# A change to a kernel

A Trainium2 kernel in raw Bass. Each change is traced through the code before it is run; then its result is given, and at the end why.

## The inputs

From the reference program:

~~~python
D_MODEL = 1024
BATCH = 1
SEQ = 1024
DEPTH = 1
N_HEADS_ATTN = 8
N_KV_GROUPS = 2
HEADS_PER_GROUP = N_HEADS_ATTN // N_KV_GROUPS
HEAD_DIM = 64
ATTN_WIDTH = N_HEADS_ATTN * HEAD_DIM
KV_WIDTH = N_KV_GROUPS * HEAD_DIM
CMP_BLOCK = 32
CMP_STRIDE = 16
CMP_HIDDEN = 2 * HEAD_DIM
SEL_BLOCK = 64
N_SEL = 16
WINDOW = 512
SEL_QCHUNK = 32
WIN_QBLOCK = 128
ROPE_THETA = 10000.0
FORCE_SCORE = 1.0e4
MASK_VALUE = -1.0e30
SSM_WIDTH = 256
SSM_GROUP = 16
SSM_GROUPS = SSM_WIDTH // SSM_GROUP
SSM_STATE = 64
DT_MIN = 0.001
DT_MAX = 0.1
NORM_EPS = 1e-6
N_BRANCHES = 2
IN_SPLITS = (ATTN_WIDTH, 6 * KV_WIDTH, 3 * N_HEADS_ATTN, ATTN_WIDTH,
             SSM_WIDTH, SSM_WIDTH, N_BRANCHES * D_MODEL)
IN_WIDTH = sum(IN_SPLITS)
IN_OFFSETS = tuple(int(v) for v in np.cumsum(IN_SPLITS)[:-1])
kernel_name = "hybrid_nsa_s5_gated_block"
~~~

The reference program's inputs, by name, type and shape:

~~~text
x: float32 [1, 1024, 1024]
c: float32 [1, 1024]
w_ada: float32 [1, 1024, 3072]
b_ada: float32 [1, 3072]
norm_gain: float32 [1, 1024]
w_in: float32 [1, 1024, 4376]
pe_cmp_k: float32 [1, 32, 64]
w_cmp_k1: float32 [1, 2048, 128]
b_cmp_k1: float32 [1, 128]
w_cmp_k2: float32 [1, 128, 64]
pe_cmp_v: float32 [1, 32, 64]
w_cmp_v1: float32 [1, 2048, 128]
b_cmp_v1: float32 [1, 128]
w_cmp_v2: float32 [1, 128, 64]
lam_re: float32 [1, 16, 64]
lam_im: float32 [1, 16, 64]
log_dt: float32 [1, 16]
b_re: float32 [1, 16, 64, 16]
b_im: float32 [1, 16, 64, 16]
c_re: float32 [1, 16, 16, 64]
c_im: float32 [1, 16, 16, 64]
d_skip: float32 [1, 256]
w_glu: float32 [1, 256, 512]
w_proj_attn: float32 [1, 512, 1024]
w_proj_ssm: float32 [1, 256, 1024]
w_out: float32 [1, 1024, 1024]
final_gain: float32 [1024]
~~~

## The kernel

This version passes the check below. Parts that the changes do not touch are left out, as marked.

~~~python
import math
import numpy as np
import concourse.bass as bass
from concourse import mybir
P = 128
SEQ = 1024
D_MODEL = 1024
KT = D_MODEL // P
ST = SEQ // P
HALF = 512
NC_HALF = SEQ // HALF
HEADS, GROUPS, HD = 8, 2, 64
HPG = HEADS // GROUPS
CMP_BLOCK, CMP_STRIDE = 32, 16
NCMP = (SEQ - CMP_BLOCK) // CMP_STRIDE + 1
PAIRS = CMP_BLOCK // 2
CMP_HIDDEN = 2 * HD
WIN_TILES = 512 // P
EPS = 1e-6
MASK = -1.0e30
# ... lines 21 to 28 left out
COL_Q, COL_KV, COL_GATE, COL_U, COL_ZS, COL_MA, COL_MS = 0, 512, 1280, 1816, 2072, 2328, 3352
# ... lines 30 to 33 left out
VW = HD + 2
CHUNKS = [(COL_U, 256), (COL_ZS, 256), (COL_Q, 256), (COL_Q + 256, 256), (COL_KV, 256),
          (COL_GATE, 280), (COL_GATE + 280, 256), (COL_KV + 256, 256), (COL_KV + 512, 256)]
U_, ZS_, Q0_, Q1_, KC_, Z0_, Z1_, KS_, KW_ = range(9)
CW = 280
R_H = 16544
R_K = R_H + 65536
R_V = R_K + 32768
R_Q = R_V + 8448
R_Z = R_Q + 16384
R_O = R_Z + 16384
R_W = R_O + 8192
R_C = R_W + 5 * CW * 4 * KT
def shape_tables():
# ... lines 48 to 52 left out
    rope = np.concatenate([cos, cos, -sin, sin], axis=1)
# ... lines 54 to 58 left out
    cmp_q = np.where((CMP_STRIDE * n + CMP_BLOCK - 1 <= q) & (n < NCMP), 0.0, MASK).astype(f32)
    ramp = np.zeros((1, 160), f32)
    ramp[0, 0:NCH] = np.arange(NCH) - 1
    ramp[0, NCH:NCH + 16] = np.arange(16)
    aug = np.zeros((P, 4), f32)
# ... lines 64 to 70 stand in the diff
    def mark(self, ins):
        self.n += 1
        ins.then_inc(self.sem, 1)
    def wait(self):
        self.eng.wait_ge(self.sem, self.n)
    def link(self, ins):
        self.mark(ins)
        self.wait()
def head_units():
    units = []
# ... lines 81 to 86 left out
    for c in range(NC_HALF):
        order = range(4) if c == 0 else (3, 0, 1, 2, 4, 5, 6, 7)
        for j in order:
            q0, q1 = max(P * j, HALF * c), min(P * (j + WIN_TILES + 1), HALF * (c + 1))
# ... lines 91 to 101 stand in the diff
    closes = {u: k for k, u in enumerate(sorted(last_of.values()))}
    pending = []
    for e in range(HEADS * nu + LAG + 3):
# ... lines 105 to 108 left out
        if 0 <= v < HEADS * nu:
            plan.append(("V", v))
            if v % nu in closes:
                pending.append((e + 2, 6 * (v // nu) + closes[v % nu]))
# ... lines 113 to 128 stand in the diff
          pe_cmp_v, w_cmp_v1, b_cmp_v1, w_cmp_v2, lam_re, lam_im, log_dt, b_re, b_im,
          c_re, c_im, d_skip, w_glu, w_proj_attn, w_proj_ssm, w_out, final_gain,
          t_rope, t_ident, t_masks, t_cmpq, t_cmpt, t_ramp, t_aug, out, stop_after=None):
    F, R, B = mybir.dt.float32, mybir.dt.float32r, mybir.dt.bfloat16
    ALU, ACT, AX = mybir.AluOpType, mybir.ActivationFunctionType, mybir.AxisListType
    def at(name, shape, dt, offset):
        return nc.alloc_sbuf_tensor_at(name, shape, dt, offset=offset)
    def f(ap):
        return ap.bitcast(F)
    ada = at("ada", [P, KT, 2048], F, R_H)
    ht_hi = at("ht_hi", [P, KT, SEQ], R, R_H)
    ht_lo = at("ht_lo", [P, KT, SEQ], R, R_H + 32768)
    xs = at("xs", [P, ST, D_MODEL], F, R_K)
# ... lines 142 to 148 stand in the diff
    wraw = at("wraw", [P, KT, CW], F, R_W)
    whi = [at(f"whi{s}", [P, KT, CW], R, R_W + KT * CW * 4 * (1 + s)) for s in range(2)]
    wlo = [at(f"wlo{s}", [P, KT, CW], R, R_W + KT * CW * 4 * (3 + s)) for s in range(2)]
    junk = at("junk", [P, D_MODEL], F, R_W + KT * CW * 4 * 4)
    mrow = at("mrow", [1, 2 * D_MODEL], F, R_W + KT * CW * 4 * 2)
    top = [R_C]
    def const(name, shape, dt, size=4):
        n = size * int(np.prod(shape[1:]))
# ... lines 157 to 176 stand in the diff
    modc = const("modc", [P, 2 * KT], F)
    gcol = const("gcol", [P, KT], F)
    g1 = const("g1", [P, KT], F)
# ... lines 180 to 191 left out
    sm = const("sm", [P, 12, SSM_T], F)
    ramp = const("ramp", [P, 160], F)
    dcol = const("dcol", [SC, SG], F)
# ... lines 195 to 201 stand in the diff
    bbar = [at(f"bbar{r}", [P, SSM_T, SC], F, R_V + 3072 + 512 * r) for r in range(2)]
    pw = at("pw", [P, 6, SSM_T, 9], F, R_V + 4096)
    cp = [at(f"cp{r}", [P, SSM_T, 9, SC], F, R_K + 4608 * r) for r in range(2)]
# ... lines 205 to 225 left out
    hid = [at(f"hid{r}", [P, GROUPS * NCMP], F, R_V + 512 * r) for r in range(2)]
    w2 = [at(f"w2_{r}", [P, HD], F, R_V + 1024 + 256 * r) for r in range(2)]
    w2d = at("w2d", [P, 2, HD], F, R_V + 1536)
    pec = [at(f"pec{r}", [P, PAIRS], F, R_V + 2048 + 64 * r) for r in range(2)]
# ... lines 230 to 243 stand in the diff
    at_lo = at("at_lo", [P, 4, SEQ], R, R_Q)
    so_hi = at("so_hi", [P, 2, SEQ], R, R_V)
    so_lo = at("so_lo", [P, 2, SEQ], R, R_O)
    draw = [at(f"draw{s}", [P, NW, P], F, R_W + NW * 512 * s) for s in range(2)]
    dhi = [at(f"dhi{s}", [P, NW, P], R, R_W + NW * 512 * (2 + s)) for s in range(2)]
    dlo = [at(f"dlo{s}", [P, NW, P], R, R_W + NW * 512 * (4 + s)) for s in range(2)]
# ... lines 250 to 256 stand in the diff
    mhi = [at(f"mhi{s}", [P, KT, P], R, R_W + 4096 * s) for s in range(2)]
    mlo = [at(f"mlo{s}", [P, KT, P], R, R_W + 8192 + 4096 * s) for s in range(2)]
    xr = [at(f"xr{s}", [P, D_MODEL], F, R_W + 16384 + 4096 * s) for s in range(2)]
# ... lines 260 to 265 left out
    bank = [nc.alloc_psum_tensor(f"bank{i}", [P, HALF], F) for i in range(2)]
    slc_max = nc.alloc_psum_tensor("slc_max", [P, SEQ], F)
    win_max = nc.alloc_psum_tensor("win_max", [P, SEQ], F)
    bank += [slc_max[:, 0:HALF], slc_max[:, HALF:SEQ], win_max[:, 0:HALF], win_max[:, HALF:SEQ]]
    bank += [nc.alloc_psum_tensor(f"bank{i}", [P, HALF], F) for i in (6, 7)]
    bank = [b[:, :] for b in bank]
# ... lines 272 to 275 left out
    units, plan, b7_after = attention_plan()
    NU = len(units)
# ... lines 278 to 287 left out
    s_whi, s_wlo = sem("s_whi"), sem("s_wlo")
    s_unit = sem("s_unit")
    s_evd, s_eva = sem("s_evd"), sem("s_eva")
# ... lines 291 to 294 left out
    def once(name):
        if name not in s_one:
            s_one[name] = sem("s_" + name)
        return s_one[name]
    unit_list = [(w, i) for w in range(9) for i in range(4 if w == ZS_ else ST)]
    unit_no = {u: n for n, u in enumerate(unit_list)}
# ... lines 301 to 307 stand in the diff
        w, i = unit_list[n]
        if w == U_:
            return bank[i // 2][:, (i % 2) * 256:(i % 2) * 256 + 256]
        return bank[4 + (n - ST) % 4]
# ... lines 312 to 317 left out
    with nc.Block() as block:
        @block.sync
        def _(sp):
# ... lines 321 to 329 left out
            for w, (c0, n) in enumerate(CHUNKS):
                if w >= 1:
                    sp.wait_ge(s_whi, w)
                    sp.wait_ge(s_wlo, w)
# ... lines 334 to 338 left out
                if w == Z1_:
# ... lines 340 to 345 left out
                    for r, (b, pe, b1) in enumerate(((w_cmp_k2, pe_cmp_k, b_cmp_k1),
                                                     (w_cmp_v2, pe_cmp_v, b_cmp_v1))):
                        sp.dma_start(w2[r][:, :], b[0]).then_inc(once("cmpw"), 16)
# ... lines 349 to 358 left out
            for n in range(2 * KT):
                nb, gate, proj, kp = slot_parts(n)
                if n < 2:
                    sp.wait_ge(once("norm"), 4 * HEADS)
# ... lines 363 to 375 left out
            sp.dma_start(gbias[:, :], b_ada[0:1, 2048:3072].to_broadcast([P, D_MODEL])).then_inc(once("gbias"), 16)
# ... lines 377 to 391 left out
        def _(pool):
            ch = Chain(pool, s_ch_p)
# ... lines 394 to 400 stand in the diff
            ch.link(tt(z_re, lr[:, :], dt_[:, :], ALU.mult))
            ch.link(tt(ph, li[:, :], dt_[:, :], ALU.mult))
# ... lines 403 to 414 left out
            tt(mag, z_re.unsqueeze(2).to_broadcast(J), jr, ALU.mult).then_inc(once("pw_arg"), 1)
# ... lines 416 to 430 left out
            tt(ci, ci, ta, ALU.subtract).then_inc(once("den"), 1)
# ... lines 432 to 483 left out
            tt(etmp[:, :, :], etmp[:, :, :], etmp2[:, :, :], ALU.subtract).then_inc(once("eang"), 1)
# ... lines 485 to 488 left out
            for n in range(4):
                nb, cc = divmod(n, 2)
# ... lines 491 to 499 stand in the diff
                tt(v, v, zs[:, :, P * b:P * b + P], ALU.mult).then_inc(once("az"), 1)
            for n in range(2 * KT):
                k, hf = divmod(n, 2)
                dst = gacc[:, HALF * hf:HALF * hf + HALF]
                if n > 0:
                    ch.wait()
# ... lines 506 to 516 left out
            ins.then_inc(once("gacc"), 1)
        @block.scalar
        def _(act):
            ch = Chain(act, s_ch_a)
            def a(o, i, fn=ACT.Copy, **kw):
                return nc.scalar.activation(o, i, fn, **kw)
# ... lines 523 to 528 left out
            act.dma_start(cqload[:, :, :], t_cmpq.rearrange("(i p) n -> p i n", p=P)).then_inc(s_small, 16)
            act.dma_start(ctload[:, :], t_cmpt).then_inc(s_small, 16)
            act.dma_start(rope[:, :, :, :], t_rope.rearrange("(i p) (a d) -> p i a d", p=P, a=2)).then_inc(s_small, 16)
            act.dma_start(aug[:, :], t_aug).then_inc(s_small, 16)
            SMALL = 16 * 8
            for gp in range(2):
# ... lines 535 to 538 left out
                act.dma_start(dt_[half, :], log_dt[0].rearrange("(t g) -> g t", g=2)[gp:gp + 1, :]
                              .to_broadcast([SS, SSM_T]), **sl).then_inc(s_ssmp, 16)
# ... lines 541 to 543 left out
            act.dma_start(ramp[:, :], t_ramp.to_broadcast([P, 160])).then_inc(s_ssmp, 16)
            act.dma_start(dcol[:, :], d_skip[0].rearrange("(g c) -> c g", g=SG), **sl).then_inc(s_ssmp, 16)
            for r, src in enumerate((C_RE, C_IM)):
                for t in range(SSM_T):
                    act.dma_start(cld[r][SC * t:SC * t + SC, :].rearrange("c (g s) -> c g s", g=2),
                                  src[2 * t:2 * t + 2].rearrange("g c s -> c g s")).then_inc(once("cld"), 16)
# ... lines 550 to 552 left out
            a(dt_[:, :], dt_[:, :], ACT.Exp).then_inc(once("dt"), 1)
# ... lines 554 to 569 left out
            a(pw[:, 1, :, :], pw[:, 1, :, :], ACT.Exp).then_inc(once("pw_fn"), 1)
# ... lines 571 to 575 left out
            def split_w(w):
# ... lines 577 to 580 left out
                a(whi[w % 2][:, :, 0:n], wraw[:, :, 0:n]).then_inc(s_whi, 1)
# ... lines 582 to 642 left out
            def kc_values(i):
                n = unit_no[(KC_, i)]
                act.wait_ge(s_evd, read_count(reads_d, n + 1))
                if i >= 4:
                    act.wait_ge(s_tr, first["kc"] + 4)
                src = unit_bank(n)[:, P:2 * P].rearrange("p (g d) -> p g d", g=GROUPS)
                a(catc[i % 4][:, 1, :, :, :], src.unsqueeze(2).to_broadcast([P, GROUPS, 2, HD])).then_inc(s_eva, 1)
# ... lines 650 to 667 left out
            for w in (Z0_, Z1_):
                for i in range(ST):
                    n = unit_no[(w, i)]
                    act.wait_ge(s_unit, n + 1)
                    if w == Z0_:
                        act.wait_ge(s_evd, read_count(reads_d, n + 1))
# ... lines 674 to 677 left out
                    a(zs[:, i, c0:c0 + 256], unit_bank(n)[:, o:o + 256], ACT.Silu).then_inc(s_eva, 1)
                if w == Z0_:
                    split_w(7)
                    for r in range(2):
                        act.wait_ge(once("hid"), r + 1)
# ... lines 683 to 687 left out
            act.wait_ge(s_evd, read_count(reads_d, unit_no[(Z1_, 0)]))
            a(gates[:, :, :], gates[:, :, :], ACT.Sigmoid).then_inc(once("gates"), 1)
            for b, w in enumerate((KS_, KW_)):
# ... lines 691 to 701 stand in the diff
                    a(kcat[m % 2][:, :, 0, :], rt1[:, 0:P].rearrange("p (g d) -> p g d", g=GROUPS))\
                        .then_inc(once("khi"), 1)
                    bk = fill(first["ks"] + m)
# ... lines 705 to 711 stand in the diff
                        act.wait_ge(once("qrot"), 2 * ST)
                    if h >= 1:
                        act.wait_ge(once("qt"), 2 * h)
# ... lines 715 to 736 stand in the diff
                    br, cc, j = units[e % NU][0:3]
                    if e % NU + 1 == NU or units[e % NU + 1][0:2] != (br, cc):
                        n = 6 * (e // NU) + 2 * br + cc
                        act.wait_ge(once("pv"), e + 1)
                        if n >= 2:
                            act.wait_ge(once("ot"), n - 1)
                        a(osb[n % 2][:, :], bank[6][0:HD + 1, :]).then_inc(once("osb"), 1)
            def split_d(n):
                rows = KT + (4 if n % 2 == 0 else 2)
# ... lines 746 to 748 left out
                a(dhi[n % 2][:, 0:rows, :], draw[n % 2][:, 0:rows, :]).then_inc(once("dhi"), 1)
            act.wait_ge(once("norm"), 4 * HEADS)
# ... lines 751 to 771 left out
            for k in range(KT):
# ... lines 773 to 776 left out
                if k == 0:
                    split_m = lambda i: a(mhi[i % 2][:, :, :], mt[:, :, P * i:P * i + P]).then_inc(once("mhi"), 1)
# ... lines 779 to 791 left out
        def _(dve):
            ch = Chain(dve, s_ch_d)
            V = nc.vector
            def tt(o, a, b, op):
                return V.tensor_tensor(o, a, b, op)
            dve.wait_ge(s_small, 16 * 8)
            V.tensor_copy(identb[:, :], ident[:, :]).then_inc(once("identb"), 1)
            V.tensor_copy(maskb[:, :, :], mload[:, :, :]).then_inc(s_masks, 1)
            V.tensor_copy(cmpq[:, :, :], cqload[:, :, :]).then_inc(s_masks, 1)
            V.tensor_copy(cmpt[:, :], ctload[:, :]).then_inc(s_masks, 1)
            V.memset(one11[0:1, 0:1], 1.0).then_inc(once("one11"), 1)
            dve.wait_ge(s_sq, ST)
            V.tensor_scalar(ss[:, :], ss[:, :], 1.0 / D_MODEL, EPS, ALU.mult, ALU.add).then_inc(s_var, 1)
# ... lines 805 to 823 left out
            def h_lo(k):
                dve.wait_ge(s_hhi, k + 1)
                tt(ht_lo[:, k, :], xt[:, k, :], f(ht_hi[:, k, :]), ALU.subtract).then_inc(s_hlo, 1)
            def split_w(w):
                n = CHUNKS[w][1]
                dve.wait_ge(s_whi, w + 1)
                tt(wlo[w % 2][:, :, 0:n], wraw[:, :, 0:n], f(whi[w % 2][:, :, 0:n]), ALU.subtract).then_inc(s_wlo, 1)
# ... lines 831 to 835 left out
                    h_lo(k - 1)
            h_lo(KT - 1)
# ... lines 838 to 844 stand in the diff
                a2 = rt2[:, 0:width].rearrange("p (h a d) -> p h a d", h=hn, a=2)
                shp = [P, hn, 2, HD // 2]
# ... lines 847 to 853 stand in the diff
                    dve.wait_ge(s_unit, n + 1)
                    if w == Q0_ and i == 0:
# ... lines 856 to 860 left out
                    dve.wait_ge(s_evd, read_count(reads_d, n + 1))
                    dst = qa[:, 2 * (w - Q0_):2 * (w - Q0_) + 2, i, :]
                    ch.wait()
# ... lines 864 to 869 left out
            def states():
# ... lines 871 to 883 left out
                ch.wait()
# ... lines 885 to 896 left out
            def kc_keys(i):
# ... lines 898 to 901 left out
                if i >= 1:
                    dve.wait_ge(once("kcat"), i)
# ... lines 904 to 906 left out
                dve.wait_ge(s_evd, read_count(reads_d, n + 1))
# ... lines 908 to 910 left out
                ch.wait()
                tt(catc[i % 4][:, 0, :, :, :],
                   rt1[:, 0:P].rearrange("p (g d) -> p g d", g=GROUPS).unsqueeze(2).to_broadcast(shp),
                   rt2[:, 0:P].rearrange("p (g d) -> p g d", g=GROUPS).unsqueeze(2).to_broadcast(shp),
                   ALU.add).then_inc(once("kcat"), 1)
            def next_rows(hf):
                for q in range(4):
# ... lines 918 to 921 left out
                    lo = hf * HALF
# ... lines 923 to 938 left out
            for i in range(ST):
                n = unit_no[(Z0_, i)]
                dve.wait_ge(s_unit, n + 1)
                V.tensor_copy(gates[:, i, :], unit_bank(n)[:, 0:NGATE]).then_inc(s_evd, 1)
# ... lines 943 to 947 left out
            V.tensor_copy(w2d[:, :, :], w2[0][:, :].unsqueeze(1).to_broadcast([P, 2, HD])).then_inc(once("w2d"), 1)
            ch.mark(V.memset(f(k1c[:, :, :]), 0.0))
            ch.link(V.memset(f(k2c[:, :, :]), 0.0))
# ... lines 951 to 970 stand in the diff
                for i in range(ST):
# ... lines 972 to 983 stand in the diff
                    tt(kc_[:, :, 1, :], rt1[:, 0:P].rearrange("p (g d) -> p g d", g=GROUPS),
                       f(kc_[:, :, 0, :]), ALU.subtract).then_inc(once("klo"), 1)
                    fl = first["ks"] + m
                    dve.wait_ge(s_tr, fl + 1)
                    dve.wait_ge(once("k1"), m + 1)
                    V.tensor_copy(k2[b][0:HD, :, P * i:P * i + P],
# ... lines 990 to 998 stand in the diff
                        dve.wait_ge(once("mt"), 2 * h)
                    v = qa[:, h // 2, :, HD * (h % 2):HD * (h % 2) + HD]
# ... lines 1001 to 1006 stand in the diff
                    m = mx[h % 2]
                    dve.wait_ge(once("ms"), n + 1)
# ... lines 1009 to 1013 left out
                    if i == ST - 1:
# ... lines 1015 to 1019 left out
                        tt(q2v[:, :, :, 1], mneg[:, :, :], f(mneg_hi[:, :, :]), ALU.subtract).then_inc(once("mcat"), 1)
                        dve.wait_ge(once("mcat"), h + 1)
                elif step[0] == "N":
                    n = step[1]
                    h, r = divmod(n, 6)
                    br, cc = divmod(r, 2)
# ... lines 1026 to 1034 left out
                    if br == 0:
                        tt(dst, o3[:, :, 0:HD], wb, ALU.mult).then_inc(once("b7"), 1)
                        dve.wait_ge(once("b7"), b7_after[step])
                    else:
                        tt(otmp[:, :, :], o3[:, :, 0:HD], wb, ALU.mult).then_inc(once("b7"), 1)
                        dve.wait_ge(once("b7"), b7_after[step])
                        tt(dst, dst, otmp[:, :, :], ALU.add).then_inc(once("norm"), 1)
                        dve.wait_ge(once("norm"), 4 * h + r - 1)
            def split_d(n):
                rows = KT + (4 if n % 2 == 0 else 2)
# ... lines 1045 to 1047 left out
            for r in range(2):
                dve.wait_ge(once("sohi"), r + 1)
                tt(so_lo[:, r, :], so[:, r, :], f(so_hi[:, r, :]), ALU.subtract).then_inc(once("sosplit"), 1)
            split_d(0)
            for n in range(8):
# ... lines 1053 to 1055 left out
                tt(at_lo[:, b, hf * HALF:(hf + 1) * HALF], bank[n],
                   f(at_hi[:, b, hf * HALF:(hf + 1) * HALF]), ALU.subtract).then_inc(once("atlo"), 1)
# ... lines 1058 to 1074 left out
            for k in range(KT):
                dve.wait_ge(once("ohi"), k + 1)
                tt(olo[:, k, :], oraw[:, k, :], f(ohi[:, k, :]), ALU.subtract).then_inc(once("olo"), 1)
# ... lines 1078 to 1111 left out
        def _(pe):
            T = nc.tensor
            def mm(o, l, r, start, stop, **kw):
                return T.matmul(o, l, r, start=start, stop=stop, **kw)
            def tr(o, i, rows=P):
                return T.transpose(o, i, ident[0:rows, 0:rows])
# ... lines 1118 to 1183 left out
            def project(w, tiles=range(ST)):
                pe.wait_ge(s_whi, w + 1)
                pe.wait_ge(s_wlo, w + 1)
                wh, wl = whi[w % 2], wlo[w % 2]
                for i in tiles:
# ... lines 1189 to 1195 left out
                    else:
                        width, ts = CHUNKS[w][1], slice(P * i, P * i + P)
# ... lines 1198 to 1283 left out
            for hf in range(2):
                pe.wait_ge(once("kcat"), 4 * (hf + 1))
                pe.wait_ge(s_eva, read_count(reads_a, unit_no[(KC_, 4 * hf + 3)] + 1))
# ... lines 1287 to 1298 left out
            for r in range(2):
# ... lines 1300 to 1303 left out
                ins.then_inc(once("hid"), 1)
# ... lines 1305 to 1307 left out
            pe.wait_ge(once("hbias"), 2)
            pe.wait_ge(once("w2d"), 1)
            pe.wait_ge(once("hidev"), 1)
# ... lines 1311 to 1319 stand in the diff
                pe.wait_ge(s_whi, w + 1)
                pe.wait_ge(s_wlo, w + 1)
                wh, wl = whi[w % 2], wlo[w % 2]
                for i in range(ST + 1):
# ... lines 1324 to 1330 left out
                    if i >= 1:
# ... lines 1332 to 1335 left out
                        for g in range(GROUPS):
                            ins = tr(bank[n % 2][:, P * g:P * g + P],
                                     f(kcat[m % 2][:, g, :, :]).rearrange("p a d -> p (a d)"))
# ... lines 1339 to 1346 stand in the diff
            pe.wait_ge(s_eva, read_count(reads_a, len(unit_list)))
            pe.wait_ge(s_evd, read_count(reads_d, len(unit_list)))
# ... lines 1349 to 1364 stand in the diff
                    n, g = ST * h + i, h // HPG
                    if i == 0:
                        pe.wait_ge(once("b7"), q1_ready)
                    lhs = q1[h % 2][:, P * i:P * i + P]
# ... lines 1369 to 1373 left out
                    mm(slc_max[:, P * i:P * i + P], identb[:, :], maskb[:, 0, :], False, True).then_inc(once("ms"), 1)
# ... lines 1375 to 1378 left out
                    for s0 in range(0, cnt, 4):
                        s1 = min(s0 + 4, cnt)
                        mm(win_max[:, P * s0:P * s1], lhs, k1[1][:, g, P * (j0 + s0):P * (j0 + s1)], True, False)
# ... lines 1382 to 1400 stand in the diff
                    h, u = divmod(e, NU)
                    g = h // HPG
                    br, cc, j, lo, hi_, dg, bd = units[u]
                    if u == 0:
# ... lines 1405 to 1417 stand in the diff
                        ins = mm(o[:, n - P:n], maskb[:, 1, :], identb[:, :], False, True)
                    ins.then_inc(once("score"), 1)
                elif step[0] == "V":
# ... lines 1421 to 1423 left out
                    br, cc, j, lo, hi_, dg, bd = units[u]
                    is_first = u == 0 or units[u - 1][0:2] != (br, cc)
                    is_last = u == NU - 1 or units[u + 1][0:2] != (br, cc)
# ... lines 1427 to 1437 stand in the diff
                    pe.wait_ge(once("b7"), b7)
                    for q in range(4):
                        ins = tr(bank[7][:, VW * q:VW * q + HD + 1], osb[n % 2][:, P * q:P * q + P], HD + 1)
                    ins.then_inc(once("ot"), 1)
                    b7 += 1
            pe.wait_ge(once("b7"), b7)
            pe.wait_ge(once("az"), 4)
            pe.wait_ge(once("mwr"), ST * HEADS)
# ... lines 1446 to 1451 left out
            for nb in range(KT):
                for kind in range(2):
                    n = 2 * nb + kind
                    wh, wl = dhi[n % 2], dlo[n % 2]
# ... lines 1456 to 1475 left out
            pe.wait_ge(once("gacc"), 1)
# ... lines 1477 to 1513 left out
~~~

## The check

Each version is built for the chip and then run in the instruction-level simulator with its race detector on. The run must end, and the outputs must be finite and agree with the reference within bounds. A version can fail by a data race, a semaphore race, a deadlock, NaN or inf, wrong values, a read of memory that it has not written, or a refusal by the build. The simulator fills memory that was never written with NaN and refuses most reads of bytes that still belong to an earlier tile.

## Change 1, to the kernel above

~~~diff
--- before.py
+++ after.py
@@ -64,7 +64,7 @@
     for b in range(3):
         aug[HD + 2 * b:HD + 2 * b + 2, b] = 1.0
     return {"t_rope": rope, "t_ident": ident, "t_masks": np.concatenate([causal, band], 1),
-            "t_cmpq": cmp_q, "t_cmpt": np.ascontiguousarray(cmp_q.T), "t_ramp": ramp, "t_aug": aug}
+            "t_cmpq": cmp_q, "t_cmpt": np.concatenate([cmp_q.T, cmp_q.T], 0), "t_ramp": ramp, "t_aug": aug}
 class Chain:
     def __init__(self, eng, sem):
         self.eng, self.sem, self.n = eng, sem, 0
@@ -91,11 +91,12 @@
             last = j + WIN_TILES
             units.append((2, c, j, q0, q1, P * j >= HALF * c, HALF * c <= P * last < HALF * (c + 1)))
     return units
+LAG = 3
 def attention_plan():
     units = head_units()
     nu = len(units)
-    LAG = 2
-    plan = [("MQ", 0)] + [("MX", 0, i) for i in range(ST)] + [("MM", 0)]
+    plan = [("PQ", 0), ("MQ", 0, 0), ("MQ", 0, 1)] + [("MX", 0, i) for i in range(ST)]
+    plan += [("MM", 0, 0), ("MM", 0, 1), ("PQ", 1)]
     last_of = {}
     for u, t in enumerate(units):
         last_of[(t[0], t[1])] = u
@@ -113,16 +114,18 @@
         while pending and (pending[0][0] <= e or e == HEADS * nu + LAG + 2):
             plan.append(("N", pending.pop(0)[1]))
         if h + 1 < HEADS and e < HEADS * nu:
-            if u == 1:
-                plan.append(("MQ", h + 1))
-            if u >= 3 and (u - 3) % 2 == 0 and (u - 3) // 2 < ST:
-                plan.append(("MX", h + 1, (u - 3) // 2))
-            if u == 21:
-                plan.append(("MM", h + 1))
+            if u in (1, 2):
+                plan.append(("MQ", h + 1, u - 1))
+            if u >= 4 and (u - 4) % 2 == 0 and (u - 4) // 2 < ST:
+                plan.append(("MX", h + 1, (u - 4) // 2))
+            if u in (22, 24):
+                plan.append(("MM", h + 1, (u - 22) // 2))
+            if u == 24 and h + 2 < HEADS:
+                plan.append(("PQ", h + 2))
     assert not pending
     b7_after, n = {}, 0
     for step in plan:
-        n += {"MQ": 2, "MM": 2, "N": 1}.get(step[0], 0)
+        n += step[0] in ("MQ", "MM", "N")
         b7_after[step] = n
     return units, plan, b7_after
 def build(nc, x, c, w_ada, b_ada, norm_gain, w_in, pe_cmp_k, w_cmp_k1, b_cmp_k1, w_cmp_k2,
@@ -142,7 +145,8 @@
     xt = at("xt", [P, KT, SEQ], F, R_Q)
     k1 = [at(f"k1_{b}", [P, GROUPS, SEQ], R, R_K + 16384 * (b - 1)) for b in (1, 2)]
     k2 = [at(f"k2_{b}", [P, GROUPS, SEQ], R, R_K + 16384 * (b - 1) + 8192) for b in (1, 2)]
-    vv = [at(f"vv_{b}", [P, ST, GROUPS, VW], F, R_V + 4224 * (b - 1)) for b in (1, 2)]
+    vhi = [at(f"vhi_{b}", [P, ST, GROUPS, VW], R, R_V + 4224 * (b - 1)) for b in (1, 2)]
+    vlo = [at(f"vlo_{b}", [P, ST, GROUPS, HD], R, R_W + 4096 * (b - 1)) for b in (1, 2)]
     qa = at("qa", [P, 4, ST, P], F, R_Q)
     zs = at("zs", [P, ST, 512], F, R_Z)
     so = at("so", [P, 2, SEQ], F, R_O)
@@ -157,20 +161,22 @@
         t = at(name, shape, dt, top[0])
         top[0] += (n + 31) // 32 * 32
         return t
+    rope = const("rope", [P, ST, 2, HD], F)
+    rt1 = const("rt1", [P, 256], F)
+    rt2 = const("rt2", [P, 256], F)
+    kcat = [const(f"kcat{s}", [P, GROUPS, 2, HD], R) for s in range(2)]
+    r_used = top[0]
     ident = const("ident", [P, P], F)
     identb = const("identb", [P, P], B, 2)
     maskb = const("maskb", [P, 2, P], B, 2)
     cmpq = const("cmpq", [P, ST, 64], B, 2)
-    cmpt = const("cmpt", [64, SEQ], B, 2)
-    rope = const("rope", [P, ST, 2, HD], F)
+    cmpt = const("cmpt", [P, SEQ], B, 2)
     gates = const("gates", [P, ST, NGATE], F)
     aug = const("aug", [P, 4], F)
-    k1c = const("k1c", [P, GROUPS, 64], R)
-    k2c = const("k2c", [P, GROUPS, 64], R)
-    vc = const("vc", [64, GROUPS, VW], F)
-    rt1 = const("rt1", [P, 256], F)
-    rt2 = const("rt2", [P, 256], F)
-    kcat = [const(f"kcat{s}", [P, GROUPS, 2, HD], R) for s in range(2)]
+    k1c = const("k1c", [P, GROUPS, 2, 64], R)
+    k2c = const("k2c", [P, GROUPS, 2, 64], R)
+    vchi = const("vchi", [P, GROUPS, VW], R)
+    vclo = const("vclo", [P, GROUPS, VW], R)
     ccol = const("ccol", [P, KT], F)
     scol = const("scol", [P, KT], F)
     bcol = const("bcol", [P, 2 * KT], F)
@@ -195,7 +201,7 @@
     assert top[0] <= nc.sbuf_usable_end, top[0]
     mload = at("mload", [P, 2, P], F, R_O)
     cqload = at("cqload", [P, ST, 64], F, R_O + 1024)
-    ctload = at("ctload", [64, SEQ], F, R_O + 3072)
+    ctload = at("ctload", [P, SEQ], F, R_O + 3072)
     cld = [at(f"cld{r}", [P, P], F, R_V + 512 * r) for r in range(2)]
     ct = [at(f"ct{r}", [P, SSM_T, SC], F, R_V + 1024 + 512 * r) for r in range(2)]
     bb = [at(f"bb{r}", [P, SSM_T, SC], F, R_V + 2048 + 512 * r) for r in range(2)]
@@ -230,14 +236,19 @@
     b1c = [at(f"b1c{r}", [P, 1], F, R_V + 2176 + 32 * r) for r in range(2)]
     hb = at("hb", [P, 2], F, R_V + 2240)
     kch = at("kch", [P, GROUPS * NCMP], R, R_V + 2304)
-    q1 = [at(f"q1_{s}", [P, SEQ], R, R_W + 4096 * s) for s in range(2)]
-    q2 = [at(f"q2_{s}", [P, SEQ], R, R_W + 8192 + 4096 * s) for s in range(2)]
-    qc1 = at("qc1", [P, ST, 2, HD], R, R_W + 16384)
-    qc2 = at("qc2", [P, ST, P], F, R_W + 20480)
-    NPT = 6
-    pt = [at(f"pt{s}", [P, HALF], F, R_W + 24576 + 2048 * s) for s in range(NPT)]
-    osb = [at(f"osb{s}", [HD + 1, HALF], F, R_W + 36864 + 2048 * s) for s in range(2)]
-    otmp = at("otmp", [P, 4, HD], F, R_W + 40960)
+    r_c = R_W + 8192
+    q1 = [at(f"q1_{s}", [P, SEQ], R, r_c + 4096 * s) for s in range(2)]
+    q2 = [at(f"q2_{s}", [P, SEQ], R, r_c + 8192 + 4096 * s) for s in range(2)]
+    qc1 = at("qc1", [P, ST, 2, HD], R, r_c + 16384)
+    NQ2 = HD + 6
+    qc2 = at("qc2", [P, ST, NQ2], F, r_c + 20480)
+    NPT = 4
+    pt = [at(f"pt{s}", [P, HALF], F, r_c + 22720 + 2048 * s) for s in range(NPT)]
+    plo = [at(f"plo{s}", [P, HALF], R, r_c + 22720 + 2048 * s) for s in range(NPT)]
+    phi = [at(f"phi{s}", [P, HALF], R, r_c + 30912 + 2048 * s) for s in range(NPT)]
+    osb = [at(f"osb{s}", [HD + 1, HALF], F, r_c + 39104 + 2048 * s) for s in range(2)]
+    otmp = at("otmp", [P, 4, HD], F, r_c + 43200)
+    assert r_c + 43200 + 1024 <= r_used
     NW = 12
     mt = at("mt", [P, KT, SEQ], F, R_K)
     at_hi = at("at_hi", [P, 4, SEQ], R, R_Z)
@@ -250,7 +261,7 @@
     dsig = at("dsig", [P, HALF], F, R_W + NW * 512 * 6)
     dtm = at("dtm", [P, HALF], F, R_W + NW * 512 * 6 + 2048)
     gstage = at("gstage", [P, HALF], F, R_W + NW * 512 * 6 + 4096)
-    gacc = at("gacc", [P, D_MODEL], F, R_C + 512 + 256 + 512)
+    gacc = at("gacc", [P, D_MODEL], F, R_C)
     ohi = at("ohi", [P, KT, D_MODEL], R, R_H)
     olo = at("olo", [P, KT, D_MODEL], R, R_H + 32768)
     oraw = at("oraw", [P, KT, D_MODEL], F, R_Q)
@@ -301,7 +312,7 @@
     reads_d = {U_: False, ZS_: False, Q0_: True, Q1_: True, KC_: True, Z0_: True, Z1_: False,
                KS_: True, KW_: True}
     reads_a = {U_: True, ZS_: True, Q0_: False, Q1_: False, KC_: True, Z0_: True, Z1_: True,
-               KS_: True, KW_: True}
+               KS_: False, KW_: False}
     def read_count(table, n):
         return sum(1 for w, _ in unit_list[:n] if table[w])
     def unit_bank(n):
@@ -394,7 +405,8 @@
             def tt(o, a, b, op):
                 return nc.gpsimd.tensor_tensor(o, a, b, op)
             nc.gpsimd.memset(onesq[:, :], 1.0).then_inc(once("vc0"), 1)
-            nc.gpsimd.memset(vc[:, :, :], 0.0).then_inc(once("vc0"), 1)
+            nc.gpsimd.memset(f(vchi[:, :, :]), 0.0).then_inc(once("vc0"), 1)
+            nc.gpsimd.memset(f(vclo[:, :, :]), 0.0).then_inc(once("vc0"), 1)
             z_re, ph, fr, ta, tb, nr, cr, ci, den, tc = (sm[:, i, :] for i in range(10))
             pool.wait_ge(s_ssmp, 16 * 12)
             pool.wait_ge(once("dt"), 1)
@@ -491,9 +503,17 @@
                 pool.wait_ge(once("glusig"), n + 1)
                 v = so[:, nb, cc * HALF:(cc + 1) * HALF]
                 tt(v, v, sg[:, :], ALU.mult).then_inc(once("glugate"), 1)
-            for h in range(HEADS):
-                pool.wait_ge(once("qhi"), h + 1)
-                nc.gpsimd.tensor_copy(qc1[:, :, 1, :], f(qc1[:, :, 0, :])).then_inc(once("qdup"), 1)
+            for step in plan:
+                if step[0] == "PQ":
+                    pool.wait_ge(once("qhi"), step[1] + 1)
+                    nc.gpsimd.tensor_copy(qc1[:, :, 1, :], f(qc1[:, :, 0, :])).then_inc(once("qdup"), 1)
+                elif step[0] == "S":
+                    e = step[1]
+                    n = units[e % NU][4] - units[e % NU][3]
+                    pool.wait_ge(once("exp"), e + 1)
+                    if e >= NPT:
+                        pool.wait_ge(once("pv"), e - NPT + 1)
+                    nc.gpsimd.tensor_copy(phi[e % NPT][:, 0:n], pt[e % NPT][:, 0:n]).then_inc(once("phi"), 1)
             for b in range(4):
                 pool.wait_ge(once("norm"), 8 * (b + 1))
                 v = qa[:, b, :, :]
@@ -691,11 +711,6 @@
                 for i in range(ST):
                     n = unit_no[(w, i)]
                     m = ST * b + i
-                    act.wait_ge(s_evd, read_count(reads_d, n + 1))
-                    if m == 0:
-                        act.wait_ge(once("cmpdone"), 1)
-                    a(vv[b][:, i, :, 0:HD], unit_bank(n)[:, P:2 * P].rearrange("p (g d) -> p g d", g=GROUPS))\
-                        .then_inc(s_eva, 1)
                     act.wait_ge(once("krot"), m + 1)
                     if m >= 2:
                         act.wait_ge(s_tr, first["ks"] + m - 1)
@@ -705,7 +720,7 @@
                     a(k1[b][:, :, P * i:P * i + P], bk[:, 0:2 * P].rearrange("p (g s) -> p g s", g=GROUPS))\
                         .then_inc(once("k1"), 1)
             for step in plan:
-                if step[0] == "MQ":
+                if step[0] == "PQ":
                     h = step[1]
                     if h == 0:
                         act.wait_ge(s_unit, len(unit_list))
@@ -715,22 +730,21 @@
                         act.wait_ge(once("qlo"), h)
                     v = qa[:, h // 2, :, HD * (h % 2):HD * (h % 2) + HD]
                     a(qc1[:, :, 0, :], v, scale=1.0 / math.sqrt(HD)).then_inc(once("qhi"), 1)
-                    for hf in range(2):
-                        act.wait_ge(once("qt"), 2 * h + hf + 1)
-                        a(q1[h % 2][:, hf * HALF:(hf + 1) * HALF], bank[7]).then_inc(once("b7"), 1)
+                elif step[0] == "MQ":
+                    h, hf = step[1:]
+                    act.wait_ge(once("qt"), 2 * h + hf + 1)
+                    a(q1[h % 2][:, hf * HALF:(hf + 1) * HALF], bank[7]).then_inc(once("b7"), 1)
                 elif step[0] == "MM":
-                    h = step[1]
-                    for hf in range(2):
-                        act.wait_ge(once("mt"), 2 * h + hf + 1)
-                        a(q2[h % 2][:, hf * HALF:(hf + 1) * HALF], bank[7]).then_inc(once("b7"), 1)
+                    h, hf = step[1:]
+                    act.wait_ge(once("mt"), 2 * h + hf + 1)
+                    a(q2[h % 2][0:NQ2, hf * HALF:(hf + 1) * HALF], bank[7][0:NQ2, :]).then_inc(once("b7"), 1)
                 elif step[0] == "S":
                     e = step[1]
                     br, cc, j, lo, hi_, dg, bd = units[e % NU]
-                    rows = 64 if br == 0 else P
                     act.wait_ge(once("score"), e + 1)
                     if e >= NPT:
                         act.wait_ge(once("pv"), e - NPT + 1)
-                    a(pt[e % NPT][0:rows, 0:hi_ - lo], bank[e % 2][0:rows, 0:hi_ - lo], ACT.Exp)\
+                    a(pt[e % NPT][:, 0:hi_ - lo], bank[e % 2][:, 0:hi_ - lo], ACT.Exp)\
                         .then_inc(once("exp"), 1)
                 elif step[0] == "V":
                     e = step[1]
@@ -838,7 +852,7 @@
             split_w(1)
             split_w(2)
             split_w(3)
-            def rotate(src, i, width):
+            def rotate(src, i, width, last_read=True):
                 hn = width // HD
                 v = src[:, 0:width].rearrange("p (h a d) -> p h a d", h=hn, a=2)
                 a1 = rt1[:, 0:width].rearrange("p (h a d) -> p h a d", h=hn, a=2)
@@ -847,7 +861,11 @@
                 cv = rope[:, i, 0, :].rearrange("p (a d) -> p a d", a=2).unsqueeze(1).to_broadcast(shp)
                 sv = rope[:, i, 1, :].rearrange("p (a d) -> p a d", a=2).unsqueeze(1).to_broadcast(shp)
                 ch.mark(tt(a1, v, cv, ALU.mult))
-                tt(a2, v[:, :, ::-1, :], sv, ALU.mult).then_inc(s_evd, 1)
+                ins = tt(a2, v[:, :, ::-1, :], sv, ALU.mult)
+                if last_read:
+                    ins.then_inc(s_evd, 1)
+                else:
+                    ch.mark(ins)
             def q_chunk(w, between=iter(())):
                 for i in range(ST):
                     n = unit_no[(w, i)]
@@ -951,20 +969,30 @@
             dve.wait_ge(once("kcps"), 1)
             kp = bank[2][:, 2:2 + GROUPS * NCMP]
             kp3 = kp.rearrange("p (g n) -> p g n", g=GROUPS)
-            ch.mark(V.tensor_copy(k1c[0:HD, :, 0:NCMP], kp3[0:HD]))
-            ch.mark(V.tensor_copy(k2c[0:HD, :, 0:NCMP], kp3[0:HD]))
+            for a_ in range(2):
+                ch.mark(V.tensor_copy(k1c[0:HD, :, a_, 0:NCMP], kp3[0:HD]))
+                ch.mark(V.tensor_copy(k2c[0:HD, :, a_, 0:NCMP], kp3[0:HD]))
             ch.link(V.tensor_copy(kch[HD:P, :], kp[HD:P]))
-            ch.link(tt(k1c[HD:P, :, 0:NCMP], kp3[HD:P], f(kch[HD:P, :]).rearrange("p (g n) -> p g n", g=GROUPS),
-                       ALU.subtract))
-            ch.link(V.tensor_copy(k2c[HD:P, :, :], aug[HD:P, 0:1].unsqueeze(1).to_broadcast([HD, GROUPS, 64])))
+            for a_ in range(2):
+                ch.mark(tt(k1c[HD:P, :, a_, 0:NCMP], kp3[HD:P],
+                           f(kch[HD:P, :]).rearrange("p (g n) -> p g n", g=GROUPS), ALU.subtract))
+                ch.mark(V.tensor_copy(k2c[HD:P, :, a_, :],
+                                      aug[HD:P, 0:1].unsqueeze(1).to_broadcast([HD, GROUPS, 64])))
             dve.wait_ge(once("vcps"), 1)
-            dve.wait_ge(once("vc0"), 2)
+            dve.wait_ge(once("vc0"), 3)
+            for r0 in (0, HD):
+                rows = slice(r0, r0 + NCMP)
+                for g in range(GROUPS):
+                    ch.mark(V.tensor_copy(vchi[rows, g, 0:HD], bank[3][rows, HD * g:HD * g + HD]))
+            ch.mark(V.memset(f(vchi[:, :, HD:HD + 1]), 1.0))
+            ch.wait()
             for g in range(GROUPS):
-                ch.mark(V.tensor_copy(vc[0:NCMP, g, 0:HD], bank[3][0:NCMP, HD * g:HD * g + HD]))
-            V.memset(vc[:, :, HD:HD + 1], 1.0).then_inc(once("cmpdone"), 1)
+                ch.mark(tt(vclo[0:NCMP, g, 0:HD], bank[3][0:NCMP, HD * g:HD * g + HD],
+                           f(vchi[0:NCMP, g, 0:HD]), ALU.subtract))
+            ch.wait()
             split_w(8)
             for b in range(2):
-                ch.mark(V.memset(vv[b][:, :, :, HD:VW], 1.0))
+                ch.mark(V.memset(f(vhi[b][:, :, :, HD:VW]), 1.0))
                 ch.mark(V.tensor_copy(k2[b][HD:P, :, :],
                                       aug[HD:P, b + 1:b + 2].unsqueeze(1).to_broadcast([HD, GROUPS, SEQ])))
             for b, w in enumerate((KS_, KW_)):
@@ -972,12 +1000,16 @@
                     n = unit_no[(w, i)]
                     m = ST * b + i
                     dve.wait_ge(s_unit, n + 1)
+                    if m == 0:
+                        dve.wait_ge(s_whi, len(CHUNKS))
+                        dve.wait_ge(s_wlo, len(CHUNKS))
                     if m >= 1:
                         dve.wait_ge(once("klo"), m)
-                    rotate(unit_bank(n), i, P)
-                    dve.wait_ge(s_evd, read_count(reads_d, n + 1))
-                    ch.wait()
+                    rotate(unit_bank(n), i, P, last_read=False)
+                    vsrc = unit_bank(n)[:, P:2 * P].rearrange("p (g d) -> p g d", g=GROUPS)
+                    ch.link(V.tensor_copy(vhi[b][:, i, :, 0:HD], vsrc))
                     tt(rt1[:, 0:P], rt1[:, 0:P], rt2[:, 0:P], ALU.add).then_inc(once("krot"), 1)
+                    tt(vlo[b][:, i, :, :], vsrc, f(vhi[b][:, i, :, 0:HD]), ALU.subtract).then_inc(s_evd, 1)
                     dve.wait_ge(once("krot"), m + 1)
                     dve.wait_ge(once("khi"), m + 1)
                     kc_ = kcat[m % 2]
@@ -990,9 +1022,8 @@
                                   bank[fl % 2][0:HD, 0:2 * P].rearrange("p (g s) -> p g s", g=GROUPS))\
                         .then_inc(s_trf, 1)
             dve.wait_ge(s_unit, len(unit_list))
-            ch.link(V.memset(qc2[:, :, :], 0.0))
             for step in plan:
-                if step[0] == "MQ":
+                if step[0] == "PQ":
                     h = step[1]
                     dve.wait_ge(once("qhi"), h + 1)
                     if h >= 1:
@@ -1001,6 +1032,17 @@
                     V.scalar_tensor_tensor(out=qc2[:, :, 0:HD], in0=v, scalar=1.0 / math.sqrt(HD),
                                            in1=f(qc1[:, :, 0, :]), op0=ALU.mult, op1=ALU.subtract)\
                         .then_inc(once("qlo"), 1)
+                elif step[0] == "V":
+                    v = step[1]
+                    for e in range(0 if v == 0 else v + 2, min(v + 3, HEADS * NU)):
+                        br, n = units[e % NU][0], units[e % NU][4] - units[e % NU][3]
+                        w, wh = pt[e % NPT], phi[e % NPT]
+                        dve.wait_ge(once("phi"), e + 1)
+                        if br == 0:
+                            tt(wh[HD:P, 0:n], w[HD:P, 0:n], f(wh[HD:P, 0:n]), ALU.subtract)\
+                                .then_inc(once("plo"), 1)
+                        else:
+                            tt(plo[e % NPT][:, 0:n], w[:, 0:n], f(wh[:, 0:n]), ALU.subtract).then_inc(once("plo"), 1)
                 elif step[0] == "MX":
                     _, h, i = step
                     n = ST * h + i
@@ -1311,9 +1353,10 @@
             mm(bank[2][:, 2:2 + GROUPS * NCMP], w2d[:, :, :].rearrange("p a d -> p (a d)"), hid[0][:, :],
                True, True).then_inc(once("kcps"), 1)
             pe.wait_ge(once("hidev"), 2)
-            for g in range(GROUPS):
-                ins = mm(bank[3][0:NCMP, HD * g:HD * g + HD], hid[1][:, NCMP * g:NCMP * g + NCMP], w2[1][:, :],
-                         True, True)
+            for r0 in (0, HD):
+                for g in range(GROUPS):
+                    ins = mm(bank[3][r0:r0 + NCMP, HD * g:HD * g + HD], hid[1][:, NCMP * g:NCMP * g + NCMP],
+                             w2[1][:, :], True, True)
             ins.then_inc(once("vcps"), 1)
             project(Z1_)
             def project_keys(b, w):
@@ -1339,8 +1382,8 @@
                         ins.then_inc(s_tr, 1)
             project_keys(0, KS_)
             project_keys(1, KW_)
-            K1 = lambda br, g, s: k1c[:, g, :] if br == 0 else k1[br - 1][:, g, s]
-            K2 = lambda br, g, s: k2c[:, g, :] if br == 0 else k2[br - 1][:, g, s]
+            K1 = lambda br, g, s: k1c[:, g, :, :].rearrange("p a n -> p (a n)") if br == 0 else k1[br - 1][:, g, s]
+            K2 = lambda br, g, s: (k2c[:, g, :, :].rearrange("p a n -> p (a n)") if br == 0 else k2[br - 1][:, g, s])[0:NQ2]
             b7 = 0
             pe.wait_ge(s_trf, first["kw"] + 8)
             pe.wait_ge(once("k1"), 2 * ST)
@@ -1349,16 +1392,15 @@
             pe.wait_ge(s_masks, 3)
             for step in plan:
                 if step[0] == "MQ":
-                    h = step[1]
+                    h, hf = step[1:]
                     pe.wait_ge(once("qdup"), h + 1)
-                    for hf in range(2):
-                        if b7:
-                            pe.wait_ge(once("b7"), b7)
-                        for q in range(4):
-                            ins = tr(bank[7][:, P * q:P * q + P],
-                                     f(qc1[:, 4 * hf + q, :, :]).rearrange("p a d -> p (a d)"))
-                        ins.then_inc(once("qt"), 1)
-                        b7 += 1
+                    if b7:
+                        pe.wait_ge(once("b7"), b7)
+                    for q in range(4):
+                        ins = tr(bank[7][:, P * q:P * q + P],
+                                 f(qc1[:, 4 * hf + q, :, :]).rearrange("p a d -> p (a d)"))
+                    ins.then_inc(once("qt"), 1)
+                    b7 += 1
                     q1_ready = b7
                 elif step[0] == "MX":
                     _, h, i = step
@@ -1382,19 +1424,18 @@
                     if i >= WIN_TILES:
                         mm(win_max[:, 0:P], identb[:, :], maskb[:, 1, :], False, True)
                     mm(win_max[:, P * (cnt - 1):P * cnt], identb[:, :], maskb[:, 0, :], False, True)
-                    mm(win_max[:, 640:704], lhs, k1c[:, g, :], True, False)
+                    mm(win_max[:, 640:704], lhs, k1c[:, g, 0, :], True, False)
                     mm(win_max[:, 640:704], identb[:, :], cmpq[:, i, :], False, True)\
                         .then_inc(once("mw"), 1)
                 elif step[0] == "MM":
-                    h = step[1]
+                    h, hf = step[1:]
                     pe.wait_ge(once("mcat"), h + 1)
                     pe.wait_ge(once("qlo"), h + 1)
-                    for hf in range(2):
-                        pe.wait_ge(once("b7"), b7)
-                        for q in range(4):
-                            ins = tr(bank[7][:, P * q:P * q + P], qc2[:, 4 * hf + q, :])
-                        ins.then_inc(once("mt"), 1)
-                        b7 += 1
+                    pe.wait_ge(once("b7"), b7)
+                    for q in range(4):
+                        ins = tr(bank[7][0:NQ2, P * q:P * q + P], qc2[:, 4 * hf + q, :])
+                    ins.then_inc(once("mt"), 1)
+                    b7 += 1
                     q2_ready = b7
                 elif step[0] == "S":
                     e = step[1]
@@ -1405,13 +1446,13 @@
                         pe.wait_ge(once("b7"), q2_ready)
                     if e >= 2:
                         pe.wait_ge(once("exp"), e - 1)
-                    rows, n = (64 if br == 0 else P), hi_ - lo
-                    o = bank[e % 2][0:rows, 0:n]
+                    n = hi_ - lo
+                    o = bank[e % 2][:, 0:n]
                     ks = slice(P * j, P * j + P)
                     mm(o, K1(br, g, ks), q1[h % 2][:, lo:hi_], True, False)
-                    ins = mm(o, K2(br, g, ks), q2[h % 2][:, lo:hi_], False, not (dg or bd or br == 0))
+                    ins = mm(o, K2(br, g, ks), q2[h % 2][0:NQ2, lo:hi_], False, not (dg or bd or br == 0))
                     if br == 0:
-                        ins = mm(o, identb[0:64, 0:64], cmpt[:, lo:hi_], False, True)
+                        ins = mm(o, identb[:, :], cmpt[:, lo:hi_], False, True)
                     if dg:
                         ins = mm(o[:, 0:P], maskb[:, 0, :], identb[:, :], False, not bd)
                     if bd:
@@ -1427,11 +1468,18 @@
                     n = 6 * h + 2 * br + cc
                     if is_first and n >= 1:
                         pe.wait_ge(once("osb"), n)
-                    pe.wait_ge(once("exp"), e + 1)
-                    rows = 64 if br == 0 else P
-                    v = vc[:, g, 0:HD + 1] if br == 0 else vv[br - 1][:, j, g, 0:HD + 1]
-                    mm(bank[6][0:HD + 1, lo - HALF * cc:hi_ - HALF * cc], v, pt[e % NPT][0:rows, 0:hi_ - lo],
-                       is_first, is_last).then_inc(once("pv"), 1)
+                    pe.wait_ge(once("plo"), e + 1)
+                    out_t = lambda rows: bank[6][0:rows, lo - HALF * cc:hi_ - HALF * cc]
+                    w = phi[e % NPT][:, 0:hi_ - lo]
+                    if br == 0:
+                        mm(out_t(HD + 1), vchi[:, g, 0:HD + 1], w, True, False)
+                        ins = mm(out_t(HD), vclo[:, g, 0:HD], w, False, True)
+                    else:
+                        v = vhi[br - 1][:, j, g, 0:HD + 1]
+                        mm(out_t(HD + 1), v, w, is_first, False)
+                        mm(out_t(HD), vlo[br - 1][:, j, g, :], w, False, False)
+                        ins = mm(out_t(HD + 1), v, plo[e % NPT][:, 0:hi_ - lo], False, is_last)
+                    ins.then_inc(once("pv"), 1)
                 else:
                     n = step[1]
                     pe.wait_ge(once("osb"), n + 1)
~~~

### Trace

1. The hunks in order.
   - `t_cmpt` is stacked to 128 rows.
   - `LAG` goes from 2 to 3. MQ and MM split into halves, PQ is new, and `b7_after` counts one per half.
   - `vv` becomes `vhi` in R_V plus `vlo` at R_W.
   - rope, rt1, rt2 and kcat move to the front of R_C. `k1c`, `k2c` and `cmpt` double, and `vc` becomes `vchi`/`vclo`. `ctload` grows.
   - The attention buffers shift to `r_c`, with `phi`/`plo`, `NPT = 4` and `NQ2 = 70`. `gacc` moves to R_C.
   - `reads_a` for the key chunks becomes False.
   - Pool gets a third memset, PQ and the S copies. ACT loses the V copies.
   - DVE gets V splitting, the compressed values and `plo`. PE gets the doubled vcps and the split P·V.

2. Bytes from R_W. `vlo` is 8·2·64·4 = 4096 each, so 0..8192. q1 is 8192..16384, q2 16384..24576, qc1 24576..28672. qc2 is 8·70·4 = 2240, so 28672..30912. pt is 30912..39104, phi 39104..47296, osb 47296..51392, otmp 51392..52416. R_C is at 5·280·4·8 = 44800, and rope 4096 + rt 2048 + kcat 2048 puts `r_used` at 52992. The assert holds. The only sharing with constants is with rope, rt and kcat.

3. Does `vlo` overwrite live weights? It lies in `wraw` (0..8960). At m == 0 DVE waits `s_whi` and `s_wlo` for 9, so both readers of chunk 8 are finished. `whi0` begins at 8960 and is untouched. Closed.

4. Do phi, osb and otmp hit live rope or kcat? phi[3] spans 45248..47296, inside rope. Pool writes it after `exp`, which follows `score`. PE starts scores after `s_evd` reaches its full count, `s_trf` and `k1` for all 16 key tiles. DVE's rope reads precede its last `s_evd`, and the key transposes are over by `s_trf`. The buffers are dead.

5. Constant space. Growth is 512 each for k1c and k2c, and 544 for the extra value tile: 1568 bytes, as `cmpt` with 64 rows already took its bytes on all partitions. R_C stands at 209056. The printed constants sum to about 17.8 KB, reaching roughly 226.9 KB against 224 KiB = 229376. Lines 180 to 191 are left out, so the total cannot be formed and some risk stays. `ctload` at R_O+3072 ends at 7168, under 8192.

6. Key tile m on DVE. `rotate(..., last_read=False)` marks both products. `ch.link` on the `vhi` copy waits for all three, then rt1+rt2 is formed, and the `vlo` subtraction reads a completed `vhi` and carries `s_evd`. That is one increment per unit, matching `read_count`, and it is the last bank read. rt1 is rewritten only after `klo` m. With `reads_a` False, ACT no longer reads these banks. Its `cmpdone` wait vanishes with the write it protected, and no printed waiter remains.

7. `vhi` overlays hid, w2 and kch in R_V. DVE passed `vcps`, so PE's reads of hid and w2 are complete, and `ch.wait()` closed its own kch reads. Closed.

8. Compressed values. Pool makes three `vc0` increments and DVE waits for 3. PE writes bank 3 rows 0..62 and 64..126; start 64 is a legal column position. Rows 63 and 127 of `vchi` are zero apart from the ones column, and the mask makes their exp zero. k1c's two copies give equal scores in both halves, and the residual overwrites only phi[64:128]. The product is V_hi·(P_hi+P_lo)+V_lo·P_hi, because the upper rows of `vclo` are zero. The denominator adds hi and lo. The algebra is right.

9. Is every row initialised? K2 and q2 are cut to 70 rows. qc2 columns 0:64 come from `qlo` and the last six from the mneg pairs. The `q2v` definition is left out, but three branches times two parts fill six. ACT and PE both use 0:NQ2. The removed memset protected only columns 70..127.

10. Slots by hand. Plan order is S(e), then V(e-3). At V(0) DVE makes plo 0, 1 and 2; at V(1) plo 3; generally V(v) makes v+2. PE's V(v) needs plo v+1, so index v was made at V(v-2) or at V(0). ACT's S(4) needs pv 1, from V(0), which precedes S(4). A middle S(e) needs pv e-3, from V(e-4), placed after S(e-1). At the end the `min` stops at the 208th unit. Every wait points backwards in the plan: no cycle.

11. Reuse of pt and phi. `plo` is written in place over pt after DVE waits `phi`, which follows `exp`. PE waits `plo`. ACT and Pool both wait `pv` e-NPT+1 before the slot is reused. All are ordered.

12. Heads. There are 2+12+12 = 26 units. MX falls at u = 4..18, MM at 22 and 24, then PQ(h+2). DVE's PQ waits `mt` 2(h+2), meaning MM(h+1) has finished with qc2. ACT's `qlo` wait and the neighbouring wait protect qc1; MQ(h+1) has already run at u 1 and 2. N writes head h of qa, read at PQ(h) long before.

13. Bank 7. PE waits `b7` before each group of transposes, so the ACT and DVE increments alternate under that wait. `q1_ready` is read by MX after the second MQ half, and `q2_ready` at u == 0 after both MM halves. No ambiguous wait.

14. P·V flags. The first matmul with start covers 65 rows and the full 512 columns of bank 6; later 64-row ones add. By the Trainium skill's PSUM page, the start clears bits over the bank in the written quadrants and the stop flag has no effect, so row 64 lacking a later stop is harmless.

15. `gacc` at R_C overlaps phi and osb0. Pool reaches it after `norm` 32, past every P·V and osb transpose. The draw DMAs wait `norm` 32 too.

16. No fault is found. The riskiest access is phi in the old rope bytes, closed by PE's `s_evd` and `s_trf` waits. Left over are the constant total and lines not printed. The forecast is a pass.

Verdict before the run: it passes the check (chance of passing: 79 in 100).

### Result

The version deadlocked.

~~~text
DeadlockException: Deadlock detected!
simulate(): machine quiescent with 26 timeline(s) still parked — deadlock:
  core 0 I-1653: parked on SemWait { wait: SyncWait { sync_type: semaphore, id: 211, ant_name: Some("s_qt"), wait_mode: sem_ge_imm, wait_value: Some(1), wait_reg: None }, receive_overhead_ns: 8 }
  core 0 I-271: parked on SemWait { wait: SyncWait { sync_type: semaphore, id: 149, ant_name: Some("s_norm"), wait_mode: sem_ge_imm, wait_value: Some(32), wait_reg: None }, receive_overhead_ns: 0 }
  core 0 I-3357: parked on SemWait { wait: SyncWait { sync_type: semaphore, id: 239, ant_name: Some("s_ms"), wait_mode: sem_ge_imm, wait_value: Some(1), wait_reg: None }, receive_overhead_ns: 7 }
[cut]
~~~

## Trying a fix

The printed waits are ACT's `s_qt` 1 in `MQ`, SP's `s_norm` 32 before the late weight loads, and DVE's `s_ms` 1 in `MX`; the message is cut before any PE entry. All three depend on PE. The change makes `("PQ", 0)` the first plan step, but PE's chain names only MQ, MX, MM, S and V and ends in a bare `else`, meant for N. PQ falls into it, so PE waits `osb` 1 before its first MQ. That needs ACT's copy after P·V, which needs scores, and ACT waits for PE's `qt`: a cycle. Later PQ steps would also issue stray transposes and raise `b7`. PE must ignore PQ; restricting the branch to N does that while keeping PQ for ACT, Pool and DVE. Their printed tests name PQ and N explicitly.

~~~diff
--- before.py
+++ after.py
@@ -1481,5 +1481,5 @@
                         ins = mm(out_t(HD + 1), v, plo[e % NPT][:, 0:hi_ - lo], False, is_last)
                     ins.then_inc(once("pv"), 1)
-                else:
+                elif step[0] == "N":
                     n = step[1]
                     pe.wait_ge(once("osb"), n + 1)
~~~

PE now skips PQ and reaches `MQ` for head 0, where `qdup` 1 frees the transposes and `qt` 1. Its local `b7` then rises only for MQ, MM and N, as in `b7_after`. The patch adds no bytes and no increments. The whole attention phase runs for the first time, so a slot race, an open accumulation group on row 64 or a left-out line could still fail it; the traced waits make a pass likelier. Chance of passing: 85 in 100.

The patched version stopped with an error in the simulator.

~~~text
RuntimeError: Attempt to read from psum tensor bank6 but that data is in the middle of an accumulation group. 
~~~

### A second try, on top of the first

The first fault is gone: the run is past the deadlock and shows a second one that it hid. ACT's copy into `osb` reads `bank[6][0:HD + 1, :]`, 65 rows. In the compressed branch the change opens the group with `mm(out_t(HD + 1), vchi…, True, False)`, but its only stopping matmul is `mm(out_t(HD), vclo…, False, True)`, 64 rows. Row 64, the denominator, lies in another quadrant and is never closed. The other branches end in a 65-row matmul whose stop is `is_last`, so their 64-row `vlo` term in the middle needs no change. The repair must close all 65 rows and add nothing to row 64. `vclo` is VW = 66 wide, Pool zeroes all of it and DVE fills only columns 0:HD, so 65 of its columns do both.

~~~diff
--- before.py
+++ after.py
@@ -1474,5 +1474,5 @@
                     if br == 0:
                         mm(out_t(HD + 1), vchi[:, g, 0:HD + 1], w, True, False)
-                        ins = mm(out_t(HD), vclo[:, g, 0:HD], w, False, True)
+                        ins = mm(out_t(HD + 1), vclo[:, g, 0:HD + 1], w, False, True)
                     else:
                         v = vhi[br - 1][:, j, g, 0:HD + 1]
~~~

The compressed group now starts and stops on the same 65 rows. Column 64 of `vclo` is zero, so the denominator gains 0 · w, finite because every `phi` row is written. No wait, count or byte changes; `vc0` 3 already orders the memset. The later branches end on 65 rows. What remains is a fault further on, in slot reuse, in the final phase or in accuracy, none of which has run yet. Chance of passing: 85 in 100.

The patched version passed the check.

The run confirms both patches together; the first run ended the deadlock alone, and its message led to the second hunk. The patched version was not run on a chip. It cures the deadlock and closes the group on all 65 rows, giving up only one more, zero, column in a matmul. "Their printed tests name PQ and N explicitly" is too wide: N is tested in DVE's printed branches, not in ACT's or Pool's. No other printed place needs mending.

## Why change 1 failed

A plan step whose kind has no branch of its own runs whatever the bare `else` holds. This comes from the code. Before the change the kinds were MQ, MX, MM, S, V and N, so PE's `else` could mean N alone.

The first try's run showed a second rule, the simulator's: a row may not be read in the middle of an accumulation group, as the message puts it, here while no stopping matmul has closed the group open on that row. Before the change one 65-row matmul both opened and closed the compressed group.

A chip would hang on the first fault as well; the Trainium skill's page on debugging hangs names unsatisfiable semaphore waits as a usual cause. On the second, its PSUM page says that the stop flag has no observable effect, and the added column of zeros leaves the sums as they were. The second hunk therefore only meets the simulator's rule; of the two faults, the deadlock is the one that a chip would meet.

The trace in hindsight. Step 10 fails with "Every wait points backwards in the plan: no cycle". It walked S and V only and assumed that every engine either handles or skips each step kind. Step 1 noted that PQ is new, and step 12 followed it on DVE and ACT, but no step ran PE on the first plan entry.

Step 13 missed this `else` too, though what it says of `q1_ready` and `q2_ready` holds. PE's `else` also does `b7 += 1`, while `b7_after` counts only MQ, MM and N, so the two counts would part at each PQ.

Step 14 named the narrower closing matmul and cleared it as harmless. That argument is about the chip's bits and values. The check also refuses a read inside an open group, and the first try's run failed on exactly that; the patched version stops the compressed group on `HD + 1` rows. The byte sums in step 2 and the growth in step 5 hold on recount. Of the 26 units, the 12 of the window branch can be counted in the printed lines; the rest stand in lines left out.

To carry over. When a change adds a step kind to a plan that several engines interpret, run the first entry of that kind through every engine's branch chain, and read any bare `else` as a handler for it. Compare the counters it touches with the planned counts. When one matmul becomes several of different heights, check that the stopping one covers every row that is read.
